# A change to a kernel

A Trainium2 kernel in Tile. Each change is traced through the code before it is run; then its result is given, and at the end why.

## The inputs

From the reference program:

~~~python
D_MODEL = 1024
BATCH = 1
SEQ = 2048
DEPTH = 1
CONV_WIDTH = 256
CONV_GROUPS = 4
DW_CONV_LEN = 31
GDN_HEADS = 4
GDN_HEAD_DIM = 64
GDN_WIDTH = GDN_HEADS * GDN_HEAD_DIM
GDN_SHORT_CONV = 4
GDN_CHUNK = 64
DIFF_HEADS = 4
DIFF_QK_DIM = 64
DIFF_V_DIM = 2 * DIFF_QK_DIM
DIFF_WIDTH = DIFF_HEADS * DIFF_V_DIM
MIX_WIDTH = CONV_WIDTH + GDN_WIDTH + DIFF_WIDTH
ATTN_BLOCK = 128
D_FF = -(-(8 * D_MODEL) // (3 * 256)) * 256
RMS_EPS = 1e-6
LN_EPS = 1e-5
IN_CONV = 2 * CONV_WIDTH
IN_GDN_QKV = 3 * GDN_WIDTH
IN_GDN_Z = GDN_WIDTH
IN_GDN_AB = 2 * GDN_HEADS
IN_DIFF_QK = DIFF_HEADS * 2 * DIFF_QK_DIM
IN_DIFF_V = DIFF_WIDTH
SPLIT_1 = IN_CONV
SPLIT_2 = SPLIT_1 + IN_GDN_QKV
SPLIT_3 = SPLIT_2 + IN_GDN_Z
SPLIT_4 = SPLIT_3 + IN_GDN_AB
SPLIT_5 = SPLIT_4 + IN_DIFF_QK
SPLIT_6 = SPLIT_5 + IN_DIFF_QK
IN_WIDTH = SPLIT_6 + IN_DIFF_V
kernel_name = 'hymba_style_conv_gdn_diffattn_block'
_first_inputs = setup_inputs
_narrow_inputs = setup_inputs
~~~

The reference program's inputs, by name, type and shape:

~~~text
x: float32 [1, 2048, 1024]
norm1_g: float32 [1, 1024]
w_in: float32 [1, 1024, 3080]
conv_dw_w: float32 [1, 31, 256]
conv_dw_b: float32 [1, 256]
conv_ln_g: float32 [1, 256]
conv_ln_b: float32 [1, 256]
gdn_conv_w: float32 [1, 4, 768]
gdn_a_log: float32 [1, 4]
gdn_dt_bias: float32 [1, 4]
gdn_norm_w: float32 [1, 64]
diff_lambda: float32 [1, 4, 64]
diff_subln_w: float32 [1, 128]
w_out: float32 [1, 1024, 1024]
norm2_g: float32 [1, 1024]
w_ffn_in: float32 [1, 1024, 5632]
w_ffn_out: float32 [1, 2816, 1024]
final_norm_g: float32 [1024]
~~~

## The kernel

This version passes the check below. Parts that the changes do not touch are left out, as marked.

~~~python
from contextlib import ExitStack
import numpy as np
import concourse.bass as bass
import concourse.tile as tile
from concourse import mybir
from concourse.masks import make_identity
from concourse._compat import with_exitstack
F32 = mybir.dt.float32
F32R = mybir.dt.float32r
AF = mybir.ActivationFunctionType
ALU = mybir.AluOpType
AX = mybir.AxisListType
PSUM = bass.MemoryType.PSUM
DRAM = bass.MemoryType.DRAM
P = 128
S = 2048
D = 1024
KD = D // P
U = 512
NU = S // U
TU = U // P
IN_W = 3080
H = 4
C = 64
DFF = 2816
NF = DFF // P
WS = 1024
SLOPES = [2.0 ** (-2 * (i + 1)) for i in range(H)]
NEG = -1e30
COL_CONV = 0
COL_QKV = 512
COL_Z = 1280
COL_DQ = 1544
COL_DK = 2056
COL_DV = 2568
def bcast(ap, n):
    return ap.unsqueeze(len(ap.shape)).to_broadcast(list(ap.shape) + [n])
@with_exitstack
def body(ctx: ExitStack, tc: tile.TileContext, x, norm1_g, w_in, conv_dw_w, conv_dw_b,
# ... lines 40 to 42 left out
    V, G, A, T = nc.vector, nc.gpsimd, nc.scalar, nc.tensor
    dbg = dbg or {}
    xf = x.rearrange("b s d -> (b s) d")
    of = out.rearrange("b s d -> (b s) d")
    dram = ctx.enter_context(tc.tile_pool(name="dram", bufs=1, space=DRAM))
    yT = dram.tile([D, S], F32, name="yT", tag="yT")
    qs = dram.tile([2, H, P, S], F32, name="qs", tag="qs")
    ks = dram.tile([2, H, P, S], F32, name="ks", tag="ks")
    vs = dram.tile([2, S, 512], F32, name="vs", tag="vs")
    gL = [dram.tile([H, U, C], F32, name=f"gL{u}", tag=f"gL{u}") for u in range(NU)]
    gT = [dram.tile([2, 2, H, 8, 32, 32], F32, name=f"gT{u}", tag=f"gT{u}") for u in range(NU)]
    const = ctx.enter_context(tc.tile_pool(name="const", bufs=1))
    ident = const.tile([P, P], F32, name="ident", tag="ident")
    make_identity(nc, ident)
    def cst(shape, name):
        return const.tile(shape, F32, name=name, tag=name)
# ... lines 59 to 61 left out
    def rsqrt_v(pool, name, x, n):
        y = pool.tile([P, n], F32, name=f"{name}y", tag=f"rsy{n}", bufs=1)
        t = pool.tile([P, n], F32, name=f"{name}t", tag=f"rst{n}", bufs=1)
        yi, ti = y.bitcast(mybir.dt.int32), t.bitcast(mybir.dt.int32)
        V.tensor_scalar(ti, x.bitcast(mybir.dt.int32), 1, None, op0=ALU.logical_shift_right)
        V.tensor_scalar(yi, ti, -1.0, magic, op0=ALU.mult, op1=ALU.add)
        for _ in range(3):
            V.scalar_tensor_tensor(t, y, -0.5, y, op0=ALU.mult, op1=ALU.mult)
            V.tensor_tensor(t, t, x, op=ALU.mult)
            V.scalar_tensor_tensor(y, t, 1.5, y, op0=ALU.add, op1=ALU.mult)
        return y
    def rsqrt(out_, in_, n):
        G.tensor_tensor(out_, in_, nhalf[:, :n], op=ALU.pow)
    wpool = ctx.enter_context(tc.tile_pool(name="wpool", bufs=1))
    wcount = [0]
    def hp(n=4000):
        return tc.high_priority(offset=n)
    def load_w(src, a, b, leng=None):
        i = wcount[0]
        wcount[0] += 1
        raw = wpool.tile([P, WS], F32, name=f"wr{i}", tag="wraw", bufs=2)
        wh = wpool.tile([P, WS], F32R, name=f"wh{i}", tag="wh", bufs=3)
        wl = wpool.tile([P, WS], F32R, name=f"wl{i}", tag="wl", bufs=3)
# ... lines 85 to 93 left out
    def w_in_pieces(c0, n):
        v = w_in[0].rearrange("(k p) c -> p k c", p=P)
        ks_ = ((0, 4), (4, 8)) if n <= 256 else ((0, 3), (3, 6), (6, 8))
        return [(a, load_w(v[:, a:b, c0:c0 + n], b - a, n)) for a, b in ks_]
    def w_col_piece(w, c0):
        return load_w(w[0].rearrange("(k p) c -> p k c", p=P)[:, :, c0:c0 + P], KD, P)
    def mm3(ps, lh, ll, rh, rl, start, stop):
        T.matmul(ps, lhsT=lh, rhs=rh, start=start, stop=False)
        T.matmul(ps, lhsT=lh, rhs=rl, start=False, stop=False)
        T.matmul(ps, lhsT=ll, rhs=rh, start=False, stop=stop)
    gctx = ctx.enter_context(ExitStack())
    gd = gctx.enter_context(tc.tile_pool(name="gd", bufs=1, side="right"))
    p1ctx = ExitStack()
    p1 = p1ctx.enter_context(tc.tile_pool(name="p1", bufs=1))
    ps_tp = gctx.enter_context(tc.tile_pool(name="ps_tp", bufs=2, space=PSUM, side="right"))
    ps_sc = gctx.enter_context(tc.tile_pool(name="ps_sc", bufs=1, space=PSUM, side="right"))
    ps_ga = p1ctx.enter_context(tc.tile_pool(name="ps_ga", bufs=2, space=PSUM))
    ps_mm = p1ctx.enter_context(tc.tile_pool(name="ps_mm", bufs=2, space=PSUM))
    x0 = [p1.tile([P, D], F32, name=f"x1_0_{tt}", tag="x1", bufs=2) for tt in range(2)]
    x0 += [gd.tile([P, D], F32, name=f"x1_0_{tt + 2}", tag=("kq2", "kd")[tt]) for tt in range(2)]
    with hp(20000):
        nc.sync.dma_start(x0[0], xf[0:P, :])
        g1b = p1.tile([P, D], F32, name="g1b", tag="g1b")
        nc.sync.dma_start(g1b, norm1_g.to_broadcast([P, D]))
        for tt in range(1, TU):
            nc.sync.dma_start(x0[tt], xf[tt * P:(tt + 1) * P, :])
    stg = gd.tile([40, 256], F32, name="stg", tag="pr")
# ... lines 121 to 124 left out
    stq = gd.tile([4, 768], F32, name="stq", tag="L")
# ... lines 126 to 164 left out
    def tpt(name):
        return ps_tp.tile([P, 512], F32, name=name, tag="tp")
    def norm_unit(u, pool, src_tiles, gb, hts, tpf, tag):
        for tt in range(TU):
            xt = src_tiles[tt]
            ss = pool.tile([P, 1], F32, name=f"{tag}ss{u}_{tt}", tag="nss", bufs=2)
            s2 = pool.tile([P, 2], F32, name=f"{tag}s2{u}_{tt}", tag="ns2", bufs=2)
            for g in range(2):
                jk = tpf(f"{tag}j{u}_{tt}_{g}") if u else ps_ga.tile([P, 512], F32, name=f"{tag}j{u}_{tt}_{g}", tag="ga")
# ... lines 174 to 189 left out
    def x_tile8(ps, hts, piece):
        wh, wl = piece
        for k in range(KD):
            g, kk = k // 4, k % 4
            mm3(ps, wh[:, k, :], wl[:, k, :], hts[g][:, 0, kk, :], hts[g][:, 1, kk, :], k == 0, k == KD - 1)
    def y_tile(ps, hts, pieces, tt):
        ts_ = slice(tt * P, (tt + 1) * P)
        for k0, (wh, wl) in pieces:
            for i in range(wh.shape[1]):
                k = k0 + i
                g, kk = k // 4, k % 4
                mm3(ps, hts[g][:, 0, kk, ts_], hts[g][:, 1, kk, ts_], wh[:, i, :], wl[:, i, :], k == 0, k == KD - 1)
    def gdn_conv(u, ps, ft, qtok):
        ut = gd.tile([P, 3 + U], F32, name=f"ut{u}_{ft}", tag="ut", bufs=2)
# ... lines 204 to 207 left out
        c = gd.tile([P, U], F32, name=f"cc{u}_{ft}", tag="cc")
# ... lines 209 to 211 left out
        th = gd.tile([P, U], F32, name=f"th{u}_{ft}", tag="th")
# ... lines 213 to 215 left out
        for tt in range(TU):
            T.transpose(tp[:, tt * P:(tt + 1) * P], th[:, tt * P:(tt + 1) * P], ident)
        A.copy(qtok[:, :, ft * P:(ft + 1) * P], tp.rearrange("p (t c) -> p t c", t=TU))
    def gdn_scalars(u, abt, ss):
        def sm(name, n=16):
            return gd.tile([P, n], F32, name=f"{name}{u}", tag=name)
        def v3(t):
            return t.rearrange("p (t h) -> p t h", h=H)
# ... lines 224 to 239 left out
        V.tensor_tensor(v3(g), v3(p), nea.unsqueeze(1).to_broadcast([P, TU, H]), op=ALU.mult)
# ... lines 241 to 269 left out
        return dict(g=v3(g), be=v3(be), G=v3(Gc), c1=c1, c2=c2, c3=c3,
                    EGL=EGL.rearrange("p (t h c) -> p t h c", h=H, c=2))
    def gdn_unit(u, qtok, abt, zs):
        ss = gd.tile([P, TU, 8], F32, name=f"gss{u}", tag="gss")
        for tt in range(TU):
            jk = gd.tile([P, 512], F32, name=f"gjk{u}_{tt}", tag="th")
# ... lines 276 to 278 left out
        KQ2 = gd.tile([P, TU, 4, P], F32, name=f"kq2_{u}", tag="kq2")
        kdv = gd.tile([P, TU, 8, C], F32, name=f"kd{u}", tag="kd")
        LQ = gd.tile([P, 2, H, TU, C], F32, name=f"L{u}", tag="L")
        L = LQ[:, 0]
        QKT = LQ[:, 1]
        for tt in range(TU):
            qk = qtok[:, tt, 0:512].rearrange("p (h d) -> p h d", d=C)
            pr = gd.tile([P, 8, C], F32, name=f"pr{u}_{tt}", tag="pr")
            pg_ = gd.tile([P, 8, C], F32, name=f"prg{u}_{tt}", tag="prg")
# ... lines 288 to 291 left out
            kq1 = gd.tile([P, 2, 2, P], F32, name=f"kq1_{u}_{tt}", tag="kq1")
# ... lines 293 to 304 left out
            tg = gd.tile([P, H, C], F32, name=f"tg{u}_{tt}", tag="tg")
            V.tensor_tensor(tg, mT.unsqueeze(1).to_broadcast([P, H, C]), bcast(sc["g"][:, tt, :], C), op=ALU.mult)
            gr = ps_ga.tile([P, 512], F32, name=f"gr{u}_{tt}", tag="ga")
            T.matmul(gr[:, 0:256], lhsT=bones, rhs=tg.rearrange("p h c -> p (h c)"), start=True, stop=True)
            dd = gd.tile([P, 2, H, C], F32, name=f"dd{u}_{tt}", tag="dd")
            bm = gd.tile([P, H, C], F32, name=f"bm{u}_{tt}", tag="tg")
# ... lines 311 to 319 left out
            for hp in range(2):
                kk = ps_ga.tile([P, 512], F32, name=f"kk{u}_{tt}_{hp}", tag="ga")
# ... lines 322 to 330 left out
        Lg = gd.tile([64, 32, 32], F32, name=f"Lg{u}", tag="Lg")
        Tt = gd.tile([64, 32, 32], F32, name=f"Tt{u}", tag="Tt")
# ... lines 333 to 337 left out
        for j in range(31):
            n = 31 - j
            tm = gd.tile([64, 256], F32, name=f"tm{u}_{j}", tag="R")
# ... lines 341 to 347 left out
        T1 = gd.tile([P, H, TU, 32], F32, name=f"T1_{u}", tag="T1")
# ... lines 349 to 356 left out
        for tt in range(TU):
            yp = ps_ga.tile([P, 512], F32, name=f"yp{u}_{tt}", tag="ga")
# ... lines 359 to 364 left out
            ys = gd.tile([P, H, 32], F32, name=f"ys{u}_{tt}", tag="tg")
            for r0 in (0, 64):
                A.copy(ys[r0:r0 + 32], yp[r0:r0 + 32, 0:128].rearrange("p (h x) -> p h x", h=H))
            wp = ps_ga.tile([P, 512], F32, name=f"wp{u}_{tt}", tag="ga")
# ... lines 369 to 375 left out
        for tt in range(TU):
            op = ps_sc.tile([P, 512], F32, name=f"op{u}_{tt}", tag="o")
            for ch in range(2):
                cs = slice(ch * C, ch * C + C)
                kp = ps_sc.tile([P, 512], F32, name=f"kp{u}_{tt}_{ch}", tag="sc")
# ... lines 381 to 383 left out
                R = gd.tile([P, H, C], F32, name=f"R{u}_{tt}_{ch}", tag="R")
                V.tensor_tensor(R[cs], kdv[cs, tt, 4:8], kp[cs, 0:256].rearrange("p (h e) -> p h e", h=H), op=ALU.subtract)
                vp = ps_sc.tile([P, 512], F32, name=f"vp{u}_{tt}_{ch}", tag="sc")
# ... lines 387 to 389 left out
                vn = gd.tile([P, 256], F32, name=f"vn{u}_{tt}_{ch}", tag="vn")
# ... lines 391 to 397 left out
                dp = ps_sc.tile([P, 512], F32, name=f"dp{u}_{tt}_{ch}", tag="sc")
# ... lines 399 to 406 left out
            os_ = gd.tile([P, H, C], F32, name=f"os{u}_{tt}", tag="os")
# ... lines 408 to 410 left out
            so = gd.tile([P, H], F32, name=f"so{u}_{tt}", tag="so")
# ... lines 412 to 416 left out
            if u < NU - 1:
                tp = ps_ga.tile([P, 512], F32, name=f"ot{u}_{tt}", tag="ga")
# ... lines 419 to 423 left out
            yg = gd.tile([P, 2, P], F32, name=f"yg{u}_{tt}", tag="yg", bufs=2)
# ... lines 425 to 427 left out
    def conv_mixer(u, hc):
        acc = []
        acc2 = gd.tile([P, 2, U], F32, name=f"ca{u}", tag="Tt")
        for ct in range(2):
            a = acc2[:, ct, :]
            b = gd.tile([P, U], F32, name=f"cb{u}_{ct}", tag=("pr", "prg")[ct])
            A.activation(b, hc[:, ct, 0:U], AF.Identity, bias=cwT[:, ct, 31:32], scale=cwT[:, ct, 0:1])
            for j in range(1, 10):
                m = gd.tile([P, U], F32, name=f"cm{u}_{ct}_{j}", tag=("kq1", "dd")[j % 2])
                A.activation(m, hc[:, ct, j:j + U], AF.Copy, scale=cwT[:, ct, j:j + 1])
                G.tensor_tensor(b, b, m, op=ALU.add)
            V.tensor_scalar(a, hc[:, ct, 10:10 + U], cwT[:, ct, 10:10 + 1], None, op0=ALU.mult)
            for j in range(10 + 1, 31):
                V.scalar_tensor_tensor(a, hc[:, ct, j:j + U], cwT[:, ct, j:j + 1], a, op0=ALU.mult, op1=ALU.add)
            V.tensor_tensor(a, a, b, op=ALU.add)
            acc.append(a)
        xn = gd.tile([P, TU, 256], F32, name=f"cxn{u}", tag="Lg")
        for tt in range(TU):
            tp = ps_sc.tile([P, 512], F32, name=f"ctp{u}_{tt}", tag="o")
            for ct in range(2):
                T.transpose(tp[:, ct * P:(ct + 1) * P], acc[ct][:, tt * P:(tt + 1) * P], ident)
            st = gd.tile([P, 6], F32, name=f"cst{u}_{tt}", tag="cst", bufs=2)
            V.bn_stats(st, tp[:, 0:256])
            mv = gd.tile([P, 2], F32, name=f"cmv{u}_{tt}", tag="cmv", bufs=2)
            V.bn_aggr(mv, st)
            rs_ = gd.tile([P, 1], F32, name=f"crs{u}_{tt}", tag="crs", bufs=2)
            V.tensor_scalar_add(rs_, mv[:, 1:2], 1e-5)
            rsqrt(rs_, rs_, 1)
            V.tensor_scalar(xn[:, tt, :], tp[:, 0:256], mv[:, 0:1], rs_, op0=ALU.subtract, op1=ALU.mult)
        for ct in range(2):
            tp = ps_sc.tile([P, 512], F32, name=f"ctq{u}_{ct}", tag="o")
            for tt in range(TU):
                T.transpose(tp[:, tt * P:(tt + 1) * P], xn[:, tt, ct * P:(ct + 1) * P], ident)
            yl = acc[ct]
            A.activation(yl, tp, AF.Identity, bias=cwT[:, ct, 33:34], scale=cwT[:, ct, 32:33])
# ... lines 463 to 466 left out
    def ln1(u):
        xts = list(x0) if u == 0 else []
        for tt in range(TU if u else 0):
            xt = p1.tile([P, D], F32, name=f"x1_{u}_{tt}", tag="x1", bufs=2)
            nc.scalar.dma_start(xt, xf[u * U + tt * P:u * U + (tt + 1) * P, :])
            xts.append(xt)
        hts = [p1.tile([P, 2, 4, U], F32R, name=f"ht{u}_{g}", tag="ht", bufs=4) for g in range(2)]
        norm_unit(u, p1, xts, g1b, hts, tpt, "n")
        return hts
    nhts = ln1(0)
    for ct in range(2):
# ... lines 478 to 486 left out
    for u in range(NU):
        tok = slice(u * U, (u + 1) * U)
        hts = nhts
        def mmt(name):
            return ps_mm.tile([P, 512], F32, name=name, tag="mm")
        qtok = gd.tile([P, TU, 768], F32, name=f"qtok{u}", tag="qtok")
        for ft in range(6):
            ps = mmt(f"mq{u}_{ft}")
            x_tile8(ps, hts, w_col_piece(w_in, COL_QKV + ft * P))
            with hp(8000):
                gdn_conv(u, ps, ft, qtok)
        pc = w_in_pieces(COL_Z, 264)
        zs = gd.tile([P, TU, 256], F32, name=f"zs{u}", tag="zs", bufs=2)
        abt = gd.tile([P, TU, 8], F32, name=f"abt{u}", tag="abt")
        for tt in range(TU):
            ps = mmt(f"mz{u}_{tt}")
            y_tile(ps[:, 0:264], hts, pc, tt)
            with hp():
                V.tensor_copy(abt[:, tt, :], ps[:, 256:264])
                A.activation(zs[:, tt, :], ps[:, 0:256], AF.Tanh, scale=0.5)
                V.scalar_tensor_tensor(zs[:, tt, :], zs[:, tt, :], 1.0, ps[:, 0:256], op0=ALU.add, op1=ALU.mult)
        if u + 1 < NU:
            nhts = ln1(u + 1)
        gdn_unit(u, qtok, abt, zs)
        def conv_in():
            hc = gd.tile([P, 2, 30 + U], F32, name=f"hc{u}", tag="hc")
            G.tensor_copy(hc[:, :, 0:30], hist30)
            for ct in range(2):
                pg = mmt(f"mg{u}_{ct}")
                x_tile8(pg, hts, w_col_piece(w_in, COL_CONV + 256 + ct * P))
                tg_ = hc[:, ct, 30:30 + U]
                with hp():
                    A.activation(tg_, pg, AF.Tanh, scale=0.5)
                pv = mmt(f"mv{u}_{ct}")
                x_tile8(pv, hts, w_col_piece(w_in, COL_CONV + ct * P))
                with hp():
                    V.scalar_tensor_tensor(hc[:, ct, 30:30 + U], tg_, 1.0, pv, op0=ALU.add, op1=ALU.mult)
            G.tensor_copy(hist30, hc[:, :, U:U + 30])
            return hc
        for (col, dst, scl) in ((COL_DQ, qs, 0.125), (COL_DK, ks, 1.0)):
            for h in range(H):
                if True:
                    ps = mmt(f"ma{u}_{col}_{h}")
                    x_tile8(ps, hts, w_col_piece(w_in, col + h * P))
                    s_ = scl / SLOPES[h] if scl != 1.0 else 1.0
                    qh = p1.tile([P, U], F32R, name=f"qh{u}_{col}_{h}", tag="qe", bufs=4)
                    ql = p1.tile([P, U], F32R, name=f"ql{u}_{col}_{h}", tag="qe", bufs=4)
                    with hp():
                        if s_ == 1.0:
                            A.copy(qh, ps)
                            V.tensor_tensor(ql, ps, qh.bitcast(F32), op=ALU.subtract)
                        else:
                            A.mul(qh, ps, s_)
                            V.scalar_tensor_tensor(ql, ps, s_, qh.bitcast(F32), op0=ALU.mult, op1=ALU.subtract)
                    nc.scalar.dma_start(dst[0, h, :, tok], qh.bitcast(F32))
                    nc.scalar.dma_start(dst[1, h, :, tok], ql.bitcast(F32))
        for gi_ in range(2):
            pc = w_in_pieces(COL_DV + 256 * gi_, 256)
            for tt in range(TU):
                ps = mmt(f"mw{u}_{gi_}_{tt}")
                y_tile(ps[:, 0:256], hts, pc, tt)
                qe = p1.tile([P, 2, 256], F32R, name=f"ve{u}_{gi_}_{tt}", tag="qe", bufs=4)
                with hp():
                    A.copy(qe[:, 0], ps[:, 0:256])
                    V.tensor_tensor(qe[:, 1], ps[:, 0:256], qe[:, 0].bitcast(F32), op=ALU.subtract)
                t0 = u * U + tt * P
                nc.scalar.dma_start(vs[:, t0:t0 + P, gi_ * 256:(gi_ + 1) * 256].rearrange("l p c -> p l c"), qe.bitcast(F32))
        conv_mixer(u, conv_in())
    p1ctx.close()
    if dbg.get("stop") == 1:
        nc.scalar.dma_start(dbg["yT"][0:512], yT[0:512])
        nc.scalar.dma_start(dbg["qs"], qs)
        nc.scalar.dma_start(dbg["ks"], ks)
        nc.scalar.dma_start(dbg["vs"], vs)
        return
    class Rot:
        def __init__(self, shape, dt, *slots):
            self.shape, self.dt, self.slots, self.i = shape, dt, list(slots), 0
        def add(self, *slots):
            self.slots += slots
        def __call__(self, name):
            pool, tag = self.slots[self.i % len(self.slots)]
            self.i += 1
            return pool.tile(self.shape, self.dt, name=name, tag=tag, bufs=1)
    def slots(pool, tag, n):
        return [(pool, f"{tag}{i}") for i in range(n)]
    def bank(*b):
        return Rot([P, 512], F32, *b)
    p2ctx = ExitStack()
    at = p2ctx.enter_context(tc.tile_pool(name="at", bufs=1, reuse_waits="tile"))
    psl = ctx.enter_context(tc.tile_pool(name="psl", bufs=1, space=PSUM, reuse_waits="tile"))
    bl = slots(psl, "bl", 4)
    sct, ptt, pot = bank(bl[0], bl[1]), bank(bl[2]), bank(bl[3])
    def at1(shape, name):
        return at.tile(shape, F32, name=name, tag=name)
    dm = at1([P, S], "dm")
    G.iota(dm, pattern=[[1, S]], base=-(S - P), channel_multiplier=-1, allow_small_or_imprecise_dtypes=True)
    G.affine_select(dm, dm, pattern=[[-1, S]], compare_op=ALU.is_ge, fill=NEG, base=S - P, channel_multiplier=1)
    sw = at1([P, 1], "sw")
    nc.sync.dma_start(sw, diff_subln_w.rearrange("o e -> e o"), allow_slow_non_contiguous=True)
    V.tensor_scalar_mul(sw, sw, 0.8 * P ** 0.5)
    epsn = at1([P, 2], "epsn")
    V.memset(epsn, 1e-6 * P)
    lv = at.tile([P, 4, C], F32, name="lv", tag="ob", bufs=2)
    nc.sync.dma_start(lv.rearrange("p a b -> p (a b)"),
                      diff_lambda.rearrange("o a b -> o (a b)").to_broadcast([P, 4 * C]))
    lp = at.tile([P, 2, C], F32, name="lp", tag="on", bufs=2)
    V.tensor_tensor(lp, lv[:, 0::2, :], lv[:, 1::2, :], op=ALU.mult)
# ... lines 595 to 599 left out
    HALF = 1024
    def attn_scores(h, i, c, qq, kt_, ls):
        W = (i + 1) * P
        q0 = (i % 2) * P
        groups = []
        for h0 in range(0, W, HALF):
            w = min(HALF, W - h0)
            cuts = list(range(0, w, 512)) + [w]
            if len(cuts) > 2 and w % 512 == P:
                cuts[-2] -= P
            groups += [(h0 + a_, b_ - a_) for a_, b_ in zip(cuts, cuts[1:])]
        es = [at.tile([P, HALF], F32, name=f"e{h}_{i}_{c}_{x}", tag=f"e{c}", bufs=E0B if c == 0 else E1B)
              for x in range((W + HALF - 1) // HALF)]
        ng = len(groups)
        mx = at.tile([P, 6], F32, name=f"mx{h}_{i}_{c}", tag="mx", bufs=6)
        for gi_, (g0, w) in enumerate(groups):
            sp = sct(f"s{h}_{i}_{c}_{gi_}")
            x, k0 = g0 // HALF, g0 % HALF
            for l in range(2):
                T.matmul(sp[:, 0:w], lhsT=qq[c][:, l, q0:q0 + P], rhs=kt_[x][c][:, k0:k0 + w], start=l == 0, stop=l == 1)
            yield 2 * w / 2400, 0.2
            d0 = (15 - i) * P + g0
            V.tensor_tensor_reduce(out=es[x][:, k0:k0 + w], in0=sp[:, 0:w], in1=dm[:, d0:d0 + w],
                                   scale=1.0, scalar=-3.0e38 if gi_ == 0 else mx[:, gi_ - 1:gi_],
                                   op0=ALU.add, op1=ALU.max, accum_out=mx[:, gi_:gi_ + 1])
        V.tensor_scalar_mul(mx[:, 4:5], mx[:, ng - 1:ng], -SLOPES[h])
        if len(es) == 1:
            A.activation(es[0][:, 0:W], es[0][:, 0:W], AF.Exp, bias=mx[:, 4:5], scale=SLOPES[h], accum_out=ls)
        else:
            A.activation(es[0], es[0], AF.Exp, bias=mx[:, 4:5], scale=SLOPES[h], accum_out=ls)
            A.activation(es[1][:, 0:W - HALF], es[1][:, 0:W - HALF], AF.Exp, bias=mx[:, 4:5], scale=SLOPES[h],
                         accum_out=mx[:, 5:6])
            G.tensor_tensor(ls, ls, mx[:, 5:6], op=ALU.add)
        return es
    def attn_pair(h, j, qq, kt_, vt):
        ptile = []
        ls = at.tile([P, 2, 2], F32, name=f"ls{h}_{j}", tag="ls", bufs=4)
        for b_, i in enumerate((2 * j, 2 * j + 1)):
            W = (i + 1) * P
            es = []
            for c in range(2):
                es.append((yield from attn_scores(h, i, c, qq, kt_, ls[:, b_, c:c + 1])))
                yield 0, 0
            rl = at.tile([P, 1], F32, name=f"rl{h}_{i}", tag="rl", bufs=4)
            V.reciprocal(rl, ls[:, b_, 1:2])
            V.scalar_tensor_tensor(rl, ls[:, b_, 0:1], nlam, rl, op0=ALU.mult, op1=ALU.mult)
            for x, e0 in enumerate(es[0]):
                w = min(HALF, W - x * HALF)
                e1 = es[1][x]
                V.scalar_tensor_tensor(e0[:, 0:w], e1[:, 0:w], rl, e0[:, 0:w], op0=ALU.mult, op1=ALU.add)
            ptile.append(es[0])
        yield 0, 5
        po = pot(f"po{h}_{j}")
        for g in range(j + 1):
            pt = ptt(f"pt{h}_{j}_{g}")
            last = g == j
            n = 384 if last else 512
            for a in range(2):
                kt = 2 * g + a
                for b in range(2):
                    if last and a == 1 and b == 0:
                        continue
                    col = a * 256 + (0 if last and a == 1 else b * P)
                    T.transpose(pt[:, col:col + P], ptile[b][kt // 8][:, (kt % 8) * P:(kt % 8 + 1) * P], ident)
            yield n / 128 * 0.107, 0.2
            pp = at.tile([P, 2, 512], F32R, name=f"pp{h}_{j}_{g}", tag="pp", bufs=PPB)
            A.copy(pp[:, 0, 0:n], pt[:, 0:n])
            V.tensor_tensor(pp[:, 1, 0:n], pt[:, 0:n], pp[:, 0, 0:n].bitcast(F32), op=ALU.subtract)
            yield 0, 0.8
            for a in range(2):
                kt = 2 * g + a
                if last and a == 1:
                    o_, pc = po[:, P:2 * P], slice(256, 384)
                else:
                    o_, pc = po[:, 0:256], slice(a * 256, a * 256 + 256)
                vh, vl = vt[kt // 4][:, 0, kt % 4, :], vt[kt // 4][:, 1, kt % 4, :]
                T.matmul(o_, lhsT=vh, rhs=pp[:, 0, pc], start=kt == 0, stop=False, skip_group_check=True)
                T.matmul(o_, lhsT=vh, rhs=pp[:, 1, pc], start=False, stop=False, skip_group_check=True)
                T.matmul(o_, lhsT=vl, rhs=pp[:, 0, pc], start=False, stop=last and a == 1,
                         skip_group_check=True)
            yield n / 128 * 0.16, 0
        ob = at.tile([P, 256], F32, name=f"ob{h}_{j}", tag="ob", bufs=2)
        V.tensor_copy(ob, po[:, 0:256])
        return h, j, ls, ob
    def attn_finish(h, j, ls, ob):
        to = ptt(f"to{h}_{j}")
        for b in range(2):
            T.transpose(to[:, b * P:(b + 1) * P], ob[:, b * P:(b + 1) * P], ident)
        yield 0.22, 2
        so = at.tile([P, 2], F32, name=f"aso{h}_{j}", tag="aso", bufs=2)
        l2 = at.tile([P, 2], F32, name=f"al2{h}_{j}", tag="al2", bufs=2)
        on = at.tile([P, 2, P], F32, name=f"on{h}_{j}", tag="on", bufs=2)
        for b in range(2):
            A.activation(on[:, b, :], to[:, b * P:(b + 1) * P], AF.Square, accum_out=so[:, b:b + 1])
        G.tensor_tensor(l2, ls[:, :, 0], ls[:, :, 0], op=ALU.mult)
        G.tensor_tensor(l2, l2, epsn[:, 0:2], op=ALU.mult)
        G.tensor_tensor(so, so, l2, op=ALU.add)
        rsqrt(so, so, 2)
        for b in range(2):
            V.tensor_scalar(on[:, b, :], to[:, b * P:(b + 1) * P], so[:, b:b + 1], None, op0=ALU.mult)
        t2 = ptt(f"t2{h}_{j}")
        for b in range(2):
            T.transpose(t2[:, b * P:(b + 1) * P], on[:, b, :], ident)
        yield 0.22, 0
        ya = at.tile([P, 256], F32, name=f"ya{h}_{j}", tag="ob", bufs=2)
        V.tensor_scalar(ya, t2[:, 0:256], sw, None, op0=ALU.mult)
        nc.sync.dma_start(yT[512 + h * P:512 + (h + 1) * P, j * 256:(j + 1) * 256], ya)
    kv = {}
    def load_kv(h, u):
        tok = slice(u * U, (u + 1) * U)
        kt_, vt = kv.setdefault(h, ([], []))
        if u % 2 == 0:
            kt_.append([at.tile([P, HALF], F32R, name=f"kk{h}_{u}_{c}_{len(kv)}", tag="kk", bufs=KKB) for c in range(2)])
        for c in range(2):
            for l in range(2):
                nc.sync.dma_start(kt_[-1][c][l * C:l * C + C, (u % 2) * U:(u % 2 + 1) * U].bitcast(F32),
                                  ks[l, h, c * C:c * C + C, tok])
        v = at.tile([P, 2, 4, P], F32R, name=f"vv{h}_{u}", tag="vv", bufs=VVB)
        for l in range(2):
            nc.sync.dma_start(v[:, l].bitcast(F32), vs[l, tok, h * P:(h + 1) * P].rearrange("(t p) c -> p t c", p=P))
        vt.append(v)
    def load_q(h, j):
        qq = []
        for c in range(2):
            q = at.tile([P, 2, 256], F32R, name=f"qq{h}_{j}_{c}", tag="qq", bufs=QQB)
            for r in range(2):
                nc.sync.dma_start(q[r * C:r * C + C].bitcast(F32),
                                  qs[:, h, c * C:c * C + C, j * 256:(j + 1) * 256].rearrange("l p t -> p l t"))
            qq.append(q)
        return qq
    KKB, VVB, QQB, PPB, E0B, E1B = 4, 4, 4, 2, 4, 2
    def attn_unit(h, u):
        for j in (2 * u, 2 * u + 1):
            f = yield from attn_pair(h, j, load_q(h, j), *kv[h])
            yield from attn_finish(*f)
    def attn_first():
        for h in range(H):
            load_kv(h, 0)
            yield from attn_unit(h, 0)
            kv.pop(h)
    def attn_rest():
        for h in range(H):
            load_kv(h, 0)
            yield 0, 6
            for u in range(1, NU):
                load_kv(h, u)
                yield from attn_unit(h, u)
            kv.pop(h)
    for _ in attn_first():
        pass
    gctx.close()
    p3ctx = ctx.enter_context(ExitStack())
    pa = p3ctx.enter_context(tc.tile_pool(name="pa", bufs=1, side="right", reuse_waits="tile"))
    psr = p3ctx.enter_context(tc.tile_pool(name="psr", bufs=1, space=PSUM, side="right", reuse_waits="tile"))
    br = slots(psr, "br", 4)
    gut, dnt = bank(br[0], br[1]), bank(br[2])
    ptt.add(br[3])
    g2b = pa.tile([P, D], F32, name="g2b", tag="g2b")
    nc.sync.dma_start(g2b, norm2_g.to_broadcast([P, D]))
    ytt = Rot([P, 2, 4, U], F32R, *slots(pa, "h3", 2))
    h3t = Rot([P, 2, 4, U], F32R, *slots(pa, "h3", 2))
    x2t = Rot([P, D], F32, *slots(pa, "x2", 4))
    xnt = Rot([P, D], F32, *slots(pa, "xn", 1))
    yrt = Rot([P, U], F32, *slots(pa, "yr", 2))
    ftt = Rot([P, U], F32, *slots(pa, "ft", 2))
    act = Rot([P, 2, U], F32R, *slots(pa, "ac", 4))
    def norm2(u, x2, hts, t3t):
        for tt in range(TU):
            xt = x2[tt]
            xn = xnt(f"x3n{u}_{tt}")
            ss = pa.tile([P, 1], F32, name=f"x3s{u}_{tt}", tag="nss", bufs=2)
            A.activation(xn, xt, AF.Square, accum_out=ss)
            V.tensor_scalar(ss, ss, 1.0 / D, 1e-6, op0=ALU.mult, op1=ALU.add)
            rsqrt(ss, ss, 1)
            V.scalar_tensor_tensor(xn, xt, ss, g2b, op0=ALU.mult, op1=ALU.mult)
            for g in range(2):
                yield 0.43
                tp = t3t(f"x3t{u}_{tt}_{g}")
                for k in range(4):
                    T.transpose(tp[:, k * P:(k + 1) * P], xn[:, (4 * g + k) * P:(4 * g + k + 1) * P], ident)
                tv = tp.rearrange("p (k t) -> p k t", k=4)
                hv = hts[g][:, 0, :, tt * P:(tt + 1) * P]
                lv_ = hts[g][:, 1, :, tt * P:(tt + 1) * P]
                A.copy(hv, tv)
                V.tensor_tensor(lv_, tv, hv.bitcast(F32), op=ALU.subtract)
    def load_unit(u):
        yts = []
        for g in range(2):
            yt = ytt(f"yt{u}_{g}")
            for k in range(4):
                yr = yrt(f"yr{u}_{g}_{k}")
                nc.sync.dma_start(yr, yT[(g * 4 + k) * P:(g * 4 + k + 1) * P, u * U:(u + 1) * U])
                A.copy(yt[:, 0, k, :], yr)
                G.tensor_tensor(yt[:, 1, k, :], yr, yt[:, 0, k, :].bitcast(F32), op=ALU.subtract)
            yts.append(yt)
        x2 = []
        for tt in range(TU):
            xt = x2t(f"x2_{u}_{tt}")
            nc.sync.dma_start(xt, xf[u * U + tt * P:u * U + (tt + 1) * P, :])
            x2.append(xt)
        return yts, x2
    def out_proj(u, yts, x2, na):
        for hf in range(2):
            for t0 in range(0, TU, na):
                pss = [gut(f"po3_{u}_{hf}_{tt}") for tt in range(t0, t0 + na)]
                for e2 in range(4):
                    wh, wl = load_w(w_out[0, e2 * 256:(e2 + 1) * 256, hf * 512:(hf + 1) * 512].rearrange(
                        "(k p) c -> p k c", p=P), 2, 512)
                    for tt in range(t0, t0 + na):
                        for k in range(2):
                            kk = (e2 % 2) * 2 + k
                            ts_ = slice(tt * P, (tt + 1) * P)
                            yield 0.65
                            mm3(pss[tt - t0], yts[e2 // 2][:, 0, kk, ts_], yts[e2 // 2][:, 1, kk, ts_], wh[:, k, :],
                                wl[:, k, :], e2 == 0 and k == 0, e2 == 3 and k == 1)
                for tt in range(t0, t0 + na):
                    xs_ = x2[tt][:, hf * 512:(hf + 1) * 512]
                    V.tensor_tensor(xs_, xs_, pss[tt - t0], op=ALU.add)
    def x_tile8g(ps, hts, piece):
        wh, wl = piece
        for k in range(KD):
            yield 0.65
            g, kk = k // 4, k % 4
            mm3(ps, wh[:, k, :], wl[:, k, :], hts[g][:, 0, kk, :], hts[g][:, 1, kk, :], k == 0, k == KD - 1)
    def up(u, hts, f0, nf):
        acts = []
        for f in range(f0, f0 + nf):
            pg = gut(f"pg{u}_{f}")
            yield from x_tile8g(pg, hts, w_col_piece(w_ffn_in, f * P))
            pu = gut(f"pu{u}_{f}")
            yield from x_tile8g(pu, hts, w_col_piece(w_ffn_in, DFF + f * P))
            t_ = ftt(f"ft{u}_{f}")
            A.activation(t_, pg, AF.Tanh, scale=0.5)
            V.scalar_tensor_tensor(t_, t_, 1.0, pg, op0=ALU.add, op1=ALU.mult)
            V.scalar_tensor_tensor(t_, t_, 0.5, pu, op0=ALU.mult, op1=ALU.mult)
            ac = act(f"ac{u}_{f}")
            A.copy(ac[:, 0], t_)
            V.tensor_tensor(ac[:, 1], t_, ac[:, 0].bitcast(F32), op=ALU.subtract)
            acts.append(ac)
        return acts
    def w_down(f0, nf, hf):
        return [load_w(w_ffn_out[0, r0 * P:r0 * P + 256, hf * 512:(hf + 1) * 512].rearrange("(k p) c -> p k c", p=P), 2, 512)
                for r0 in range(f0, f0 + nf, 2)]
    def down(u, x2, acts, f0, nf, pcs, hf, tt):
        pd = dnt(f"pd{u}_{f0}_{hf}_{tt}")
        ts_ = slice(tt * P, (tt + 1) * P)
        for f in range(nf):
            yield 0.65
            wh, wl = pcs[f // 2]
            mm3(pd, acts[f][:, 0, ts_], acts[f][:, 1, ts_], wh[:, f % 2, :], wl[:, f % 2, :], f == 0, f == nf - 1)
        xs_ = x2[tt][:, hf * 512:(hf + 1) * 512]
        V.tensor_tensor(xs_, xs_, pd, op=ALU.add)
    def final(u, xt, tt):
        xo = xnt(f"xo{u}_{tt}")
        ss = pa.tile([P, 1], F32, name=f"xos{u}_{tt}", tag="nss", bufs=2)
        A.activation(xo, xt, AF.Square, accum_out=ss)
        V.tensor_scalar(ss, ss, 1.0 / D, 1e-6, op0=ALU.mult, op1=ALU.add)
        rsqrt(ss, ss, 1)
        V.scalar_tensor_tensor(xo, xt, ss, fgb, op0=ALU.mult, op1=ALU.mult)
        nc.sync.dma_start(of[u * U + tt * P:u * U + (tt + 1) * P, :], xo)
    def start_unit(u, na, t3t):
        yts, x2 = load_unit(u)
        yield from out_proj(u, yts, x2, na)
        hts = [h3t(f"h3_{u}_{g}") for g in range(2)]
        yield from norm2(u, x2, hts, t3t)
        return x2, hts
    def down_all(u, x2, acts, f0, nf):
        for hf in range(2):
            pcs = w_down(f0, nf, hf)
            for tt in range(TU):
                yield from down(u, x2, acts, f0, nf, pcs, hf, tt)
    def ffn0(box):
        x2, hts = yield from start_unit(0, 2, dnt)
        f0 = 0
        for nf in [2, 4, 4, 4, 4]:
            acts = yield from up(0, hts, f0, nf)
            yield from down_all(0, x2, acts, f0, nf)
            f0 += nf
        acts = yield from up(0, hts, f0, 4)
        box.append((x2, hts, acts))
    def merge(lead, fill, ratio):
        want = done = 0.0
        live = True
        for cost, pause in lead:
            want += cost * ratio + pause
            while live and done < want:
                x = next(fill, None)
                if x is None:
                    live = False
                else:
                    done += x
        for _ in fill:
            pass
    box = []
    with ExitStack():
        merge(attn_rest(), ffn0(box), 0)
    p2ctx.close()
    x2, hts, acts = box[0]
    pb = p3ctx.enter_context(tc.tile_pool(name="pb", bufs=1, reuse_waits="tile"))
    gut.add(bl[2], bl[3])
    dnt.add(br[3])
    ytt = Rot([P, 2, 4, U], F32R, *slots(pb, "yt", 2))
    x2t.add(*slots(pb, "x2", 4))
    xnt.add(*slots(pb, "xn", 2))
    yrt.add(*slots(pb, "yr", 2))
    act.add(*slots(pb, "ac", 4))
    t3t = bank(bl[0], bl[1])
    fgb = pb.tile([P, D], F32, name="fgb", tag="fgb")
    nc.sync.dma_start(fgb, final_norm_g.rearrange("(o d) -> o d", o=1).to_broadcast([P, D]))
    def run(gen):
        while True:
            try:
                next(gen)
            except StopIteration as e:
                return e.value
    f0, nf = NF - 4, 4
    for u in range(NU):
        last = u == NU - 1
        if u:
            f0 = 0
            sizes = [4, 4, 4, 4, 4, 2] if last else [2, 4, 4, 4, 4, 4]
            for gi_, nf in enumerate(sizes):
                acts = run(up(u, hts, f0, nf))
                if gi_ < len(sizes) - 1:
                    run(down_all(u, x2, acts, f0, nf))
                    f0 += nf
        if last:
            pcs = [w_down(f0, nf, hf) for hf in range(2)]
            for tt in range(TU):
                for hf in range(2):
                    run(down(u, x2, acts, f0, nf, pcs[hf], hf, tt))
                final(u, x2[tt], tt)
        else:
            nxt = run(start_unit(u + 1, TU, t3t))
            run(down_all(u, x2, acts, f0, nf))
            for tt in range(TU):
                final(u, x2[tt], tt)
            x2, hts = nxt
_INS = ['x', 'norm1_g', 'w_in', 'conv_dw_w', 'conv_dw_b', 'conv_ln_g', 'conv_ln_b', 'gdn_conv_w', 'gdn_a_log',
        'gdn_dt_bias', 'gdn_norm_w', 'diff_lambda', 'diff_subln_w', 'w_out', 'norm2_g', 'w_ffn_in', 'w_ffn_out',
        'final_norm_g']
def kernel(**inputs):
    import concourse.bacc as bacc
    from concourse.bass_utils import run_bass_kernel_spmd
    nc = bacc.Bacc("TRN2", target_bir_lowering=False, num_devices=1)
    arrays, args = {}, []
    for name in _INS:
        a = np.ascontiguousarray(inputs[name])
        arrays[f"in_{name}_dram"] = a
        args.append(nc.dram_tensor(f"in_{name}_dram", a.shape, mybir.dt.from_np(a.dtype), kind="ExternalInput").ap())
    args.append(nc.dram_tensor("out_0_dram", (1, S, D), F32, kind="ExternalOutput").ap())
    with tile.TileContext(nc, schedule_with_timeline_sim=True) as tc:
        body(tc, *args)
    r = run_bass_kernel_spmd(nc, [arrays], core_ids=[0])
    return r.results[0]["out_0_dram"]
~~~

## The check

Each version is built for the chip and then run in the instruction-level simulator with its race detector on. The run must end, and the outputs must be finite and agree with the reference within bounds. A version can fail by a data race, a semaphore race, a deadlock, NaN or inf, wrong values, a read of memory that it has not written, or a refusal by the build. The simulator fills memory that was never written with NaN and refuses most reads of bytes that still belong to an earlier tile. Tile gives a tile its slot at its first write; tiles of one tag take their slots in the order in which the code first writes them, while other ready work may be reordered; a deadlock over slots is found when the kernel is built. The race detector takes semaphore waits and drains, with what follows from them, as order. Queue order serves between TensorE's matmuls and transposes, except in the row-tile case below; on another engine it does not order a compute instruction's write after an earlier compute instruction's read, whatever the distance. It also counts as data races, when nothing orders them, two engines on one PSUM bank and 32-partition quadrant, reads included; two matmuls from different row tiles of one tiling mode into one bank and quadrant; and two Pool instructions in which different Q7 cores both read or both write the same 16 partitions, the cores being counted from each operand's start partition. A wait on an engine's compute instruction covers its earlier compute instructions. Most reads of SBUF or PSUM bytes last written under another tensor's name are refused, padding included.

## Change 1, to the kernel above

~~~diff
--- before.py
+++ after.py
@@ -564,10 +564,11 @@
             self.shape, self.dt, self.slots, self.i = shape, dt, list(slots), 0
         def add(self, *slots):
             self.slots += slots
-        def __call__(self, name):
+        def __call__(self, name, shape=None):
             pool, tag = self.slots[self.i % len(self.slots)]
             self.i += 1
-            return pool.tile(self.shape, self.dt, name=name, tag=tag, bufs=1)
+            return pool.tile(self.shape if shape is None else shape, self.dt if shape is None else F32, name=name,
+                             tag=tag, bufs=1)
     def slots(pool, tag, n):
         return [(pool, f"{tag}{i}") for i in range(n)]
     def bank(*b):
@@ -704,20 +705,22 @@
         ya = at.tile([P, 256], F32, name=f"ya{h}_{j}", tag="ob", bufs=2)
         V.tensor_scalar(ya, t2[:, 0:256], sw, None, op0=ALU.mult)
         nc.sync.dma_start(yT[512 + h * P:512 + (h + 1) * P, j * 256:(j + 1) * 256], ya)
-    kv = {}
     def load_kv(h, u):
-        tok = slice(u * U, (u + 1) * U)
-        kt_, vt = kv.setdefault(h, ([], []))
-        if u % 2 == 0:
-            kt_.append([at.tile([P, HALF], F32R, name=f"kk{h}_{u}_{c}_{len(kv)}", tag="kk", bufs=KKB) for c in range(2)])
-        for c in range(2):
+        kts, vts = [], []
+        for x0_ in range(0, (u + 1) * U, HALF):
+            w = min(HALF, (u + 1) * U - x0_)
+            kt_ = [at.tile([P, HALF], F32R, name=f"kk{h}_{u}_{x0_}_{c}", tag="kk", bufs=KKB) for c in range(2)]
+            for c in range(2):
+                for l in range(2):
+                    nc.sync.dma_start(kt_[c][l * C:l * C + C, 0:w].bitcast(F32), ks[l, h, c * C:c * C + C, x0_:x0_ + w])
+            kts.append(kt_)
+        for v_ in range(u + 1):
+            v = at.tile([P, 2, 4, P], F32R, name=f"vv{h}_{u}_{v_}", tag="vv", bufs=VVB)
             for l in range(2):
-                nc.sync.dma_start(kt_[-1][c][l * C:l * C + C, (u % 2) * U:(u % 2 + 1) * U].bitcast(F32),
-                                  ks[l, h, c * C:c * C + C, tok])
-        v = at.tile([P, 2, 4, P], F32R, name=f"vv{h}_{u}", tag="vv", bufs=VVB)
-        for l in range(2):
-            nc.sync.dma_start(v[:, l].bitcast(F32), vs[l, tok, h * P:(h + 1) * P].rearrange("(t p) c -> p t c", p=P))
-        vt.append(v)
+                nc.sync.dma_start(v[:, l].bitcast(F32),
+                                  vs[l, v_ * U:(v_ + 1) * U, h * P:(h + 1) * P].rearrange("(t p) c -> p t c", p=P))
+            vts.append(v)
+        return kts, vts
     def load_q(h, j):
         qq = []
         for c in range(2):
@@ -728,25 +731,19 @@
             qq.append(q)
         return qq
     KKB, VVB, QQB, PPB, E0B, E1B = 4, 4, 4, 2, 4, 2
-    def attn_unit(h, u):
-        for j in (2 * u, 2 * u + 1):
-            f = yield from attn_pair(h, j, load_q(h, j), *kv[h])
-            yield from attn_finish(*f)
-    def attn_first():
+    def attn_unit(u):
         for h in range(H):
-            load_kv(h, 0)
-            yield from attn_unit(h, 0)
-            kv.pop(h)
-    def attn_rest():
-        for h in range(H):
-            load_kv(h, 0)
-            yield 0, 6
-            for u in range(1, NU):
-                load_kv(h, u)
-                yield from attn_unit(h, u)
-            kv.pop(h)
-    for _ in attn_first():
-        pass
+            kts, vts = load_kv(h, u)
+            for j in (2 * u, 2 * u + 1):
+                f = yield from attn_pair(h, j, load_q(h, j), kts, vts)
+                yield from attn_finish(*f)
+    def run(gen):
+        while True:
+            try:
+                next(gen)
+            except StopIteration as e:
+                return e.value
+    run(attn_unit(0))
     gctx.close()
     p3ctx = ctx.enter_context(ExitStack())
     pa = p3ctx.enter_context(tc.tile_pool(name="pa", bufs=1, side="right", reuse_waits="tile"))
@@ -754,16 +751,19 @@
     br = slots(psr, "br", 4)
     gut, dnt = bank(br[0], br[1]), bank(br[2])
     ptt.add(br[3])
-    g2b = pa.tile([P, D], F32, name="g2b", tag="g2b")
-    nc.sync.dma_start(g2b, norm2_g.to_broadcast([P, D]))
     ytt = Rot([P, 2, 4, U], F32R, *slots(pa, "h3", 2))
     h3t = Rot([P, 2, 4, U], F32R, *slots(pa, "h3", 2))
     x2t = Rot([P, D], F32, *slots(pa, "x2", 4))
-    xnt = Rot([P, D], F32, *slots(pa, "xn", 1))
+    xnt = Rot([P, D], F32, *slots(pa, "xn", 2))
     yrt = Rot([P, U], F32, *slots(pa, "yr", 2))
     ftt = Rot([P, U], F32, *slots(pa, "ft", 2))
     act = Rot([P, 2, U], F32R, *slots(pa, "ac", 4))
+    def gain(name, g):
+        t = act(name, [P, D])
+        nc.sync.dma_start(t, g.to_broadcast([P, D]))
+        return t
     def norm2(u, x2, hts, t3t):
+        g2b = gain(f"g2b{u}", norm2_g)
         for tt in range(TU):
             xt = x2[tt]
             xn = xnt(f"x3n{u}_{tt}")
@@ -849,7 +849,7 @@
             mm3(pd, acts[f][:, 0, ts_], acts[f][:, 1, ts_], wh[:, f % 2, :], wl[:, f % 2, :], f == 0, f == nf - 1)
         xs_ = x2[tt][:, hf * 512:(hf + 1) * 512]
         V.tensor_tensor(xs_, xs_, pd, op=ALU.add)
-    def final(u, xt, tt):
+    def final(u, xt, tt, fgb):
         xo = xnt(f"xo{u}_{tt}")
         ss = pa.tile([P, 1], F32, name=f"xos{u}_{tt}", tag="nss", bufs=2)
         A.activation(xo, xt, AF.Square, accum_out=ss)
@@ -868,73 +868,48 @@
             pcs = w_down(f0, nf, hf)
             for tt in range(TU):
                 yield from down(u, x2, acts, f0, nf, pcs, hf, tt)
-    def ffn0(box):
-        x2, hts = yield from start_unit(0, 2, dnt)
-        f0 = 0
-        for nf in [2, 4, 4, 4, 4]:
-            acts = yield from up(0, hts, f0, nf)
-            yield from down_all(0, x2, acts, f0, nf)
-            f0 += nf
-        acts = yield from up(0, hts, f0, 4)
-        box.append((x2, hts, acts))
-    def merge(lead, fill, ratio):
-        want = done = 0.0
-        live = True
-        for cost, pause in lead:
-            want += cost * ratio + pause
-            while live and done < want:
-                x = next(fill, None)
-                if x is None:
-                    live = False
-                else:
-                    done += x
-        for _ in fill:
-            pass
-    box = []
-    with ExitStack():
-        merge(attn_rest(), ffn0(box), 0)
-    p2ctx.close()
-    x2, hts, acts = box[0]
-    pb = p3ctx.enter_context(tc.tile_pool(name="pb", bufs=1, reuse_waits="tile"))
-    gut.add(bl[2], bl[3])
-    dnt.add(br[3])
-    ytt = Rot([P, 2, 4, U], F32R, *slots(pb, "yt", 2))
-    x2t.add(*slots(pb, "x2", 4))
-    xnt.add(*slots(pb, "xn", 2))
-    yrt.add(*slots(pb, "yr", 2))
-    act.add(*slots(pb, "ac", 4))
-    t3t = bank(bl[0], bl[1])
-    fgb = pb.tile([P, D], F32, name="fgb", tag="fgb")
-    nc.sync.dma_start(fgb, final_norm_g.rearrange("(o d) -> o d", o=1).to_broadcast([P, D]))
-    def run(gen):
-        while True:
-            try:
-                next(gen)
-            except StopIteration as e:
-                return e.value
-    f0, nf = NF - 4, 4
+    def fin_gain(u):
+        return gain(f"fgb{u}", final_norm_g.rearrange("(o d) -> o d", o=1))
+    for u in range(1, NU):
+        run(attn_unit(u))
+    fgb = None
+    x2, hts = run(start_unit(0, 2, dnt))
     for u in range(NU):
         last = u == NU - 1
-        if u:
-            f0 = 0
-            sizes = [4, 4, 4, 4, 4, 2] if last else [2, 4, 4, 4, 4, 4]
-            for gi_, nf in enumerate(sizes):
-                acts = run(up(u, hts, f0, nf))
-                if gi_ < len(sizes) - 1:
-                    run(down_all(u, x2, acts, f0, nf))
-                    f0 += nf
+        f0 = 0
+        sizes = [4, 4, 4, 4, 4, 2] if last else [2, 4, 4, 4, 4, 4]
+        for gi_, nf in enumerate(sizes):
+            if (u, gi_) == (1,3):
+                p2ctx.close()
+                pb = p3ctx.enter_context(tc.tile_pool(name="pb", bufs=1, reuse_waits="tile"))
+                gut.add(bl[2], bl[3])
+                dnt.add(br[3])
+                ytt = Rot([P, 2, 4, U], F32R, *slots(pb, "yt", 2))
+                x2t.add(*slots(pb, "x2", 4))
+                xnt.add(*slots(pb, "xn", 2))
+                yrt.add(*slots(pb, "yr", 2))
+                act.add(*slots(pb, "ac", 4))
+                t3t = bank(bl[0], bl[1])
+                fgb = pb.tile([P, D], F32, name="fgb", tag="fgb")
+                nc.sync.dma_start(fgb, final_norm_g.rearrange("(o d) -> o d", o=1).to_broadcast([P, D]))
+            acts = run(up(u, hts, f0, nf))
+            if gi_ < len(sizes) - 1:
+                run(down_all(u, x2, acts, f0, nf))
+                f0 += nf
         if last:
             pcs = [w_down(f0, nf, hf) for hf in range(2)]
             for tt in range(TU):
                 for hf in range(2):
                     run(down(u, x2, acts, f0, nf, pcs[hf], hf, tt))
-                final(u, x2[tt], tt)
+                final(u, x2[tt], tt, fgb)
         else:
-            nxt = run(start_unit(u + 1, TU, t3t))
+            if fgb is not None:
+                nxt = run(start_unit(u + 1, TU, t3t))
             run(down_all(u, x2, acts, f0, nf))
+            fg = fin_gain(u) if fgb is None else fgb
             for tt in range(TU):
-                final(u, x2[tt], tt)
-            x2, hts = nxt
+                final(u, x2[tt], tt, fg)
+            x2, hts = nxt if fgb is not None else run(start_unit(u + 1, 2, dnt))
 _INS = ['x', 'norm1_g', 'w_in', 'conv_dw_w', 'conv_dw_b', 'conv_ln_g', 'conv_ln_b', 'gdn_conv_w', 'gdn_a_log',
         'gdn_dt_bias', 'gdn_norm_w', 'diff_lambda', 'diff_subln_w', 'w_out', 'norm2_g', 'w_ffn_in', 'w_ffn_out',
         'final_norm_g']
~~~

### Trace

1. Hunks in order.
 - `Rot.__call__` takes an optional shape; with one, the dtype becomes F32.
 - `load_kv(h, u)` now loads the whole prefix for a unit: tags `kk` (KKB=4) and `vv` (VVB=4). The `kv` dict goes.
 - `attn_unit(u)` loops over heads; `attn_first`, `attn_rest` and the merge go; `run` moves up; unit 0 runs before `gctx.close()`.
 - `g2b` leaves pool `pa`; `xnt` gets 2 `xn` slots instead of 1; `gain` takes an `act` slot (`ac0`..`ac3`).
 - `final` takes `fgb` as an argument.
 - The driver: attention units 1..3, then `start_unit(0, 2, dnt)`, then the FFN units. The switch to `pb`, with every `.add`, moves from before unit 1 to `(u, gi_) == (1,3)`. After it, `start_unit(u + 1, TU, t3t)` precedes the last `down_all`; before it, `start_unit(u + 1, 2, dnt)` follows the finals.

2. Does the shape override overflow a slot? `act` tiles are [P,2,512] F32R, 4096 bytes per partition; `gain` asks [P,1024] F32, also 4096. `gain` is written by a DMA over all columns before `norm2` or `final` reads it under its own name. The space in `pa` changes by −4096 (`g2b`) and +4096 (second `xn`), so there is no growth. Both sizes fit.

3. `load_kv` counts. u=0: `range(0, 512, 1024)` gives one chunk with w=512, 2 `kk` tiles, 1 `vv`. u=1: w=1024, 2 `kk`, 2 `vv`. u=3: chunks 0 and 1024, 4 `kk`, 4 `vv`, exactly the limits. Could a head need a fifth before releasing? The next head's loads follow the last readers of the former head in code, so they wait on earlier work only. Are unwritten columns read when w=512? For u=0 the largest i is 3, W=512; for u=2 the largest i is 11, W=1536, and the second chunk has w=512, read at k0 up to 512. `vt[kt // 4]` goes to 11 // 4 = 2, with 3 tiles loaded. All reads lie in loaded bytes.

4. Rotation of `act`. Unit 0: g2b0 is draw 0 (`ac0`), then groups 2,4,4,4,4,4 are draws 1..22, fgb0 is draw 23 (`ac3`). Unit 1: g2b1 is draw 24, groups 2,4,4 are draws 25..34. With four slots each group of 4 takes every slot, and waits on the former group's `down_all`, which stands earlier in the code. After `.add` the list has 8: groups at draws 35..38, 39..42, 43..46, i.e. slots 3..6, 7,0,1,2, 3..6. g2b2 is draw 47, slot 7, free while the last group holds 3..6. No conflict here.

5. `h3` slots. `ytt` and `h3t` share `h30`, `h31`. In unit 1 `start_unit(1, 2, dnt)` runs after unit 0's last `up`, so those slots are free; after the switch `ytt` moves to `pb` tags. When `start_unit(2)` draws `h3t`, unit 1's `up` calls all stand earlier. This closes.

6. Rotation of `x2t`, where the `.add` moved. The draw index is `self.i % len(self.slots)`.
 - Unit 0: draws 0..3, four slots, giving `pa` `x20`..`x23`.
 - Unit 1: `start_unit(1, 2, dnt)` runs before the switch, so draws 4..7 mod 4 = 0..3: again `pa` `x20`..`x23`. They wait for final(0), which comes earlier. Fine.
 - Switch at (1,3): `x2t.add(*slots(pb, "x2", 4))`, length 8.
 - Unit 2: draws 8..11 mod 8 = 0..3: `pa` `x20`..`x23` a third time, and not the `pb` slots.
 In the version before, the `.add` came after draw 3, so unit 1 got slots 4..7 and unit 2 got 0..3, alternating. Here unit 2 lands on the slots unit 1 holds.

7. Is unit 1's x2 still live when unit 2's is first written? The code at u=1 (not last, `fgb` set): `nxt = run(start_unit(u + 1, TU, t3t))`, then `run(down_all(u, x2, acts, f0, nf))`, then `final(u, x2[tt], tt, fg)`. `down` does `V.tensor_tensor(xs_, xs_, pd, op=ALU.add)` on x2_1 and `final` reads it. So x2_1_0 is released only by instructions after `start_unit(2)`. Each tag has `bufs=1`, so the load of x2_2_0 into `x20` must wait for final(1, 0).

8. Can the scheduler escape by taking `down_all(1)` first, since ready work may be reordered? It would need weights, PSUM and acts.
 - PSUM: `dnt` is br2, br3, not held by `out_proj(2)`, so that part is open.
 - `out_proj(2)`, na=4: hf=0 takes all four `gut` banks (br0, br1, bl2, bl3). Its matmuls can run from `yts`. Their release needs `V.tensor_tensor(xs_, xs_, pss[tt - t0], op=ALU.add)`, which needs x2_2 loaded, hence is blocked.
 - hf=1 draws four more `gut` tiles on the same banks: blocked. Its four `load_w` pieces use tag `wh`, bufs=3. Three can be written, none can be consumed, and the fourth waits.
 - `w_down(f0, nf, 0)` for unit 1 calls `load_w` later, on the same `wh` and `wl` tags. Tiles of one tag are first written in code order, so its first piece comes after that fourth piece and cannot be written.
 Some of `load_w` is left out, but the tags and buffer counts are printed.
 So the ring is: x2_2_0 slot → final(1, 0) → down(1) → `w_down` piece → `wh` slot → hf=1 matmul → `gut` bank → add on x2_2 → x2_2 load. No reordering breaks it.

9. Remaining places. At (1,3) `p2ctx.close()` and `pb` have the old sizes. `t3t` and `fgb` are bound before their first use in the guarded branches; `nxt` is evaluated only when set. `xnt` frames are used and released in code order. `norm2` with `dnt` holds one bank (br2) per transpose group, as in `start_unit(0, 2, dnt)` before. Nothing there fails earlier.

10. Weighing: every printed line outside `x2t` closes, and the `x2t` ring exists on every schedule. It is met while the build schedules slots, before any simulation. The forecast is that the build reports a deadlock over slots in unit 2's start.

Verdict before the run: it deadlocks (chance of passing: 4 in 100).

### Result

The version deadlocked.

~~~text
DeadlockException: Deadlock detected!
Tile yr3_1_2_22797 (needed by I-22798, InstDMACopy from kernel.py::791) is waiting for a slot of tag 'yr0' of pool 'pb' (bufs=1); all of that tag's slots are held by yr3_0_2_22780.
Tile yr3_1_3_22801 (needed by I-22802, InstDMACopy from kernel.py::791) is waiting for a slot of tag 'yr1' of pool 'pb' (bufs=1); all of that tag's slots are held by yr3_0_3_22784.
Tile yt3_0_22771 (needed by I-22782, InstTensorCopy from kernel.py::792) is waiting for a slot of tag 'yt0' of pool 'pb' (bufs=1); all of that tag's slots are held by yt2_0_19939.
Tile yr3_1_0_22789 (needed by I-22790, InstDMACopy from kernel.py::791) is waiting for a slot of tag 'yr0' of pool 'pa' (bufs=1); all of that tag's slots are held by yr3_0_0_22772.
Tile x2_2_0_19973 (needed by I-19974, InstDMACopy from kernel.py::798) is waiting for a slot of tag 'x20' of pool 'pa' (bufs=1); all of that tag's slots are held by x2_1_0_17243.
Tile yr3_1_1_22793 (needed by I-22794, InstDMACopy from kernel.py::791) is waiting for a slot of tag 'yr1' of pool 'pa' (bufs=1); all of that tag's slots are held by yr3_0_1_22776.
Tile x2_2_1_19975 (needed by I-19976, InstDMACopy from kernel.py::798) is waiting for a slot of tag 'x21' of pool 'pa' (bufs=1); all of that tag's slots are held by x2_1_1_17245.
Tile x2_2_2_19977 (needed by I-19978, InstDMACopy from kernel.py::798) is waiting for a slot of tag 'x22' of pool 'pa' (bufs=1); all of that tag's slots are held by x2_1_2_17247.
Tile x2_2_3_19979 (needed by I-19980, InstDMACopy from kernel.py::798) is waiting for a slot of tag 'x23' of pool 'pa' (bufs=1); all of that tag's slots are held by x2_1_3_17249.
Tile po3_2_1_0_20117 (needed by I-20129, InstMatmult from kernel.py::101) is waiting for a slot of tag 'br0' of pool 'psr' (bufs=1); all of that tag's slots are held by po3_2_0_0_19981.
[cut]
~~~

## Trying a fix

Steps 6 to 8 found it: x2_2_0 to x2_2_3 wait for 'x20' to 'x23' of 'pa', held by x2_1_0 to x2_1_3; po3_2_1_0 behind po3_2_0_0 on 'br0' is the same ring. Unit 2 must draw the 'pb' slots first, then unit 3 the 'pa' ones.

~~~diff
--- before.py
+++ after.py
@@ -886,5 +886,5 @@
                 dnt.add(br[3])
                 ytt = Rot([P, 2, 4, U], F32R, *slots(pb, "yt", 2))
-                x2t.add(*slots(pb, "x2", 4))
+                x2t = Rot([P, D], F32, *slots(pb, "x2", 4), *slots(pa, "x2", 4))
                 xnt.add(*slots(pb, "xn", 2))
                 yrt.add(*slots(pb, "yr", 2))
~~~

The new rotation starts at 0, so unit 2 takes the four pb slots while unit 1 keeps pa; unit 3 returns to pa after final(1). load_unit reads the rebound name, as it does ytt. Tags, sizes and counts stay. Draw 47 of act still takes a free slot for g2b2, and draw 70 takes slot 6 for g2b3, free too. A race hidden behind the build failure is the remaining risk, a small one. Chance of passing: 90 in 100.

The patched version passed the check.

The run confirms the build, the simulated values and the race check with the rebuilt `x2t`; the patched version was not run on a chip. It cures the fault: units that overlap again hold different x2 slots, so no wait and no order is added. It gives up no part of the change: the later switch to `pb` and the early `start_unit` both stay. No printed line shows another place to mend.

## Why change 1 failed

The rule that decides: a tile of a `bufs=1` tag gets its slot only when the former holder's last use is done, so two units whose x2 tiles must live at once need different slots; units 0 and 1 of the change may share theirs, since `final(0)` stands before the start of unit 1. It comes from the check's slot rule and from `Rot`, which takes a slot by draw number modulo list length.

Before the change the same `x2t.add` came after draw 3, so the units alternated between the `pa` and the `pb` slots.

On a chip. The build stops while the instructions are being ordered, so no program exists and nothing reaches a chip.

The trace in hindsight. The forecast was right. Step 6 decided it, with draws 8..11 mod 8 as 0..3; step 7 fixed the code order, and step 8 explained why reordering offers no escape. The counts of steps 3 and 4 hold. The message bears out the `x20` and `gut` links of step 8's ring. The `wh` link stays likely only: it rests on printed tag counts, with `load_w` partly left out. Step 10's view that the lines outside `x2t` close is supported by the patched version, which changes only that rotation and passes.

To carry over. When a change moves the point at which a modulo rotation of slots grows, recompute the draw index there and check that the next unit's slots differ from those of the unit still live where the next unit's start stands before that unit's last use.
